# A change to a kernel

A Trainium2 kernel in raw Bass. Each change is traced through the code before it is run; then its result is given, and at the end why.

## The inputs

From the reference program:

~~~python
D_MODEL = 1024
BATCH = 1
SEQ = 512
DEPTH = 2
N_A_LAYERS = DEPTH // 2
N_B_LAYERS = DEPTH - N_A_LAYERS
SSM_GROUP = 16
SSM_GROUPS = D_MODEL // SSM_GROUP
SSM_STATE = 64
SSM_CHUNK = 128
DT_MIN = 1e-3
DT_MAX = 1e-1
HEAD_DIM = 64
N_HEADS = D_MODEL // HEAD_DIM
N_KV_HEADS = N_HEADS // 4
GQA_GROUP = N_HEADS // N_KV_HEADS
WINDOW = 128
ATTN_BLOCK = 128
ROPE_THETA = 500000.0
ROT_DIM = HEAD_DIM // 4
D_FF = 4 * D_MODEL
PLE_DIM = 256
RMS_EPS = 1e-6
NEG_INF = -1e30
RET_HEADS = 8
RET_DK = 64
RET_DV = 128
RET_CHUNK = 128
CONV_W = 1024
CONV_K = 3
MLA_HEADS = 8
MLA_NOPE = 128
MLA_ROPE = 64
MLA_DV = 128
Q_LORA = 384
KV_LORA = 256
ROPE_BASE = 10000.0
EPS = 1e-6
N_EVEN = (DEPTH + 1) // 2
N_ODD = DEPTH // 2
RET_QK = RET_HEADS * RET_DK
RET_V = RET_HEADS * RET_DV
EVEN_SPLITS = (RET_QK, RET_QK, RET_V, RET_V, CONV_W, CONV_W, CONV_W, CONV_W)
EVEN_IN = sum(EVEN_SPLITS)
EVEN_MIX = RET_V + CONV_W
MLA_QK = MLA_NOPE + MLA_ROPE
MLA_V = MLA_HEADS * MLA_DV
def setup_inputs(seed=0):
    out = dict(first_inputs(seed))
    for name, value in second_inputs(seed + 1).items():
        if name != "x":
            out[name + "_2"] = value
    return out
def setup_inputs(seed=0):
    import zlib
    import numpy as np
    out = dict(_drawn_inputs(seed))
    spreads = {}
    factors = {'norm_mix': 3.442,
     'ssm_lambda_re': 8.0,
     'kv_norm': 5.161,
     'attn_sinks': 3.323,
     'norm_ple': 8.0,
     'post_norm_2': 2.852,
     'even_conv_b_2': 8.0,
     'ret_gn_2': 5.016,
     'q_a_norm_2': 8.0,
     'kv_a_norm_2': 4.708}
    for name, (base, spread) in spreads.items():
        noise = np.random.default_rng([zlib.crc32(name.encode()), seed]).standard_normal(out[name].shape)
        drawn = base * np.exp(spread * noise) if base else spread * noise
        out[name] = __import__('jax').numpy.asarray(drawn.astype(out[name].dtype))
    for name, factor in factors.items():
        out[name] = (out[name] * factor).astype(out[name].dtype)
    return out
~~~

## The kernel

This version passes the check below. Parts that the changes do not touch are left out, as marked.

~~~python
from contextlib import ExitStack
import numpy as np
import concourse.bass as bass
from concourse import mybir
F32 = mybir.dt.float32
FR = mybir.dt.float32r
I32 = mybir.dt.int32
ALU = mybir.AluOpType
ACT = mybir.ActivationFunctionType
AX_X = mybir.AxisListType.X
P = 128
TOK = 512
# ... lines 13 to 28 left out
NB = TOK // P
# ... lines 30 to 38 left out
PHASES = [
# ... lines 40 to 43 left out
    ("gate1", 8, 1), ("even", 56, 1), ("eout", 16, 1), ("odd", 6, 1), ("qb", 6, 2), ("kvb", 4, 4), ("mgate", 8, 1), ("oout", 8, 1),
]
N_OUT = {"eout": 8}
S0, SEG0, OUT0, NSTR, SEGS = {}, {}, {}, {}, {}
_s = _g = _o = 0
for _name, _n, _k in PHASES:
    S0[_name], SEG0[_name], OUT0[_name], NSTR[_name], SEGS[_name] = _s, _g, _o, _n, _k
# ... lines 51 to 62 left out
for _name, _n in [("ident", P), ("perm1", P), ("perm2", P), ("ones", P), ("half", 1),
                  ("eps", 1), ("halfpi", 1), ("sgn", 1), ("nsgn", 1), ("turn", 1), ("round", 1), ("inv", 1), ("gam", 4), ("zeta", RH), ("chunk", NC)]:
# ... lines 65 to 94 left out
def program(nc, a):
    with ExitStack() as top:
# ... lines 97 to 100 left out
        ps = top.enter_context(nc.psum_tensor("ps", [P, 8, 512], F32))
# ... lines 102 to 153 left out
        cols = area(main, "cols", [P, 64])
# ... lines 155 to 207 left out
        seg_done = sem("seg_done")
        evac = sem("evac")
# ... lines 210 to 228 left out
        v_bank, v_scale = sem("v_bank"), sem("v_scale")
# ... lines 230 to 240 left out
        tok_sq, tok_eps, tok_root, tok_inv = sem("tok_sq"), sem("tok_eps"), sem("tok_root"), sem("tok_inv")
# ... lines 242 to 260 left out
        eps = C("eps")
# ... lines 262 to 292 left out
        def toeplitz(eng, half, lags):
            eng.wait_ge(kst_ready, half + 1)
            eng.wait_ge(t_zero, 1)
            for t in lags:
                eng.dma_start(T[GH * (ST - 1 - t):P, half, GH * t:GH * (t + 1), :], kst[0:GH * (t + 1), half, :, :]).then_inc(toep[half], 16)
# ... lines 298 to 308 left out
        def token_block(half, n):
            return h[:, 4 * half:4 * half + 4, n * P:(n + 1) * P], ytok[:, n, half * TOK:(half + 1) * TOK].rearrange("p (m f) -> p m f", f=P)
        def by_token(x):
            return x.rearrange("p (c t) -> p c t", t=ST)
        def stats(un, k):
            return cols[:, 8 * (un % SLOTS1) + 2 * k:8 * (un % SLOTS1) + 2 * k + 2]
        def pair_stats(pair, k):
            s0 = 2 * pair % SLOTS1
            return cols[:, 8 * s0:8 * (s0 + 2)].rearrange("p (s k) -> p s k", s=2)[:, :, 2 * k:2 * k + 2]
        MX, NG, SUM, RC = range(4)
        finpre, eps2 = cols[:, 0:KT], cols[:, KT:KT + 1]
        tok_std, tok_rstd = cols[:, 48:48 + NB], cols[:, 48 + NB:48 + 2 * NB]
        acc2 = cu[:, 2:]
        v_rstd = cols[:, 56:56 + NB]
        tok_sum, tok_bias = (cols[:, 32:32 + NB], cols[:, 36:36 + NB]), cols[:, 40:40 + NB]
# ... lines 324 to 326 left out
        def _(sp):
# ... lines 328 to 384 left out
            def swaps_behind(t):
# ... lines 386 to 388 left out
                elif 1 < t - S0["q"] < KT:
                    m = t - S0["q"]
                    swap(2 + m, q1[:, m, :], 8, OUT0["q"] + m + 1)
                elif 0 <= t - S0["even"] < KT:
                    m = t - S0["even"]
                    swap(10 + m, (q2 if m < 4 else k2)[:, m % 4, :], 32, OUT0["even"] + m + 1)
                elif t == S0["even"] + KT + 3:
# ... lines 396 to 403 left out
            def ple_back(layer, first, seg):
                sp.wait_ge(seg_done, seg)
# ... lines 406 to 419 left out
            ple_back(0, P0, SEG0["glu"] + 16)
# ... lines 421 to 427 left out
            ple_back(1, P1, SEG0["wo"] + 8)
# ... lines 429 to 480 left out
        def _(act):
# ... lines 482 to 485 left out
            def split_strip(t, seg, slot=None, turn=None):
# ... lines 487 to 489 left out
                if not isinstance(seg, int) or seg > 0:
                    act.wait_ge(seg_done, seg)
                nc.scalar.activation(whi[:, slot, :], raw[:, slot, :], ACT.Copy).then_inc(hi_ready, 1)
            def ahead(name, l):
                t = S0[name] + l + LEAD
                if t < NS:
                    split_strip(t, SEG0[name] + SEGS[name] * l)
            def ahead_loop(name, i, j):
                t = S0[name] + j + LEAD
                split_strip(None, SEG0[name] + SEGS[name] * j + SEGS[name] * RING * i, t % RING, t // RING + 1 + i)
# ... lines 500 to 510 left out
            def root(n, bias=eps):
                nrm[0] += 1
                act.wait_ge(nrm_ps, nrm[0])
                nc.scalar.activation(std[:, :], ps[:, NRM, :], ACT.Sqrt, bias=bias, scale=1.0 / n).then_inc(nrm_std, 1)
# ... lines 515 to 553 left out
            def transposed(sl):
                for half in range(2):
                    act.wait_ge(et_ps, 2 * sl + half + 1)
                    nc.scalar.copy(ET[:, 4 * half:4 * half + 4, :], ps[:, 2 + half, :].rearrange("p (g n) -> p g n", g=4)).then_inc(et_sb, 1)
# ... lines 558 to 578 left out
            nc.scalar.activation(ssum[:, 1, :], ssum[:, 0, :], ACT.Sqrt, bias=eps, scale=1.0 / D).then_inc(std_x, 1)
# ... lines 580 to 626 left out
            def gelu(half):
                pair, b = half // 2, half % 2
                act.wait_ge(y_ps, half + 1)
                if pair >= 2:
                    act.wait_ge(yt_ps, pair - 1)
                nc.scalar.activation(yt[:, pair % 2, :, 4 * b:4 * b + 4, :], ps[:, half, :].rearrange("p (g t h) -> p t g h", g=4, t=ST),
# ... lines 633 to 658 left out
            nc.scalar.activation(rsin[:, :], rsin[:, :], ACT.Sin, scale=C("half"))
            answer(nc.scalar.activation(rcos[:, :], rcos[:, :], ACT.Sin, bias=C("halfpi"), scale=-1.0))
            for m in range(KT):
# ... lines 662 to 665 left out
                act.wait_ge(seg_done, SEG0["glu"] + 2 * m + 1)
# ... lines 667 to 670 left out
            def mlp(layer):
                root(D)
                for kind, c in (("up", 0), ("up", 1), ("down", 0), ("up", 2), ("down", 1), ("up", 3), ("down", 2), ("down", 3)):
# ... lines 674 to 683 left out
                    elif c < CHUNKS - 1:
# ... lines 685 to 693 left out
            def gate(layer):
# ... lines 695 to 710 left out
                if layer == 1:
                    act.wait_ge(seg_done, SEG0["even"])
# ... lines 713 to 716 left out
            act.wait_ge(seg_done, SEG0["kv"])
# ... lines 718 to 773 left out
            nc.scalar.activation(sq[:, :], ps[:, SX, :], ACT.Sqrt, bias=eps, scale=1.0 / D).then_inc(nrm_std, 1)
            for l in range(2, 8):
                ahead("even", l)
            def values(name, half, dst, turn, seg):
                if half == 0:
                    act.wait_ge(evac, OUT0[name] + 8)
                    act.wait_ge(v_scale, turn + 1)
                for n in range(NB):
                    if n < NB - 1:
                        act.wait_ge(v_bank, (NB - 1) * (2 * turn + half) + n + 1)
                    else:
                        act.wait_ge(seg_done, seg)
                    nc.scalar.activation(dst[:, n, half * TOK:(half + 1) * TOK], ps[:, (OUT0[name] + 8 + NB * half + n) % RING, :], ACT.Copy,
                                         scale=v_rstd[:, n:n + 1]).then_inc(evac, 1)
            for l in range(8):
                ahead("even", 8 + l)
                if l % 4 == 3:
                    values("even", l // 4, v2, 0, SEG0["even"] + 8 + l + 1)
# ... lines 792 to 803 left out
                ahead("even", 24 + 4 * t + 1)
                if t % 2:
                    root(P)
                    head_squares(2 * jp + 1)
                ahead("even", 24 + 4 * t + 2)
                asked()
                answer(nc.scalar.activation(cy[:, :], cu[:, 0:TOK], ACT.Identity, bias=gain("cb", t), scale=gain("cw", t)))
                if t % 2:
                    act.wait_ge(r_out, 2 * jp + 1)
                    root(P)
                ahead("even", 24 + 4 * t + 3)
                act.wait_ge(evac, E0 + 24 + 4 * t + 4)
                answer(nc.scalar.activation(sg[:, :], ev[:, 0, :], ACT.Silu))
                asked()
                high("A", t, cy[:, :])
            act.wait_ge(seg_done, SEG0["eout"])
            for hh in range(RH):
                act.wait_ge(r_out, hh + 1)
                high("C", hh, sgr[:, hh, :])
            for m in range(KT):
                ahead("eout", 2 * m)
                ahead("eout", 2 * m + 1)
                if m < KT - 1:
                    act.wait_ge(evac, OUT0["eout"] + m + 1)
                    answer(nc.scalar.activation(sq[:, :], ybuf[:, m, :], ACT.Square))
            nrm[0] += 1
            act.wait_ge(seg_done, SEG0["eout"] + 2 * KT)
            act.wait_ge(ssq_ready, nrm[0])
            nc.scalar.activation(sq[:, :], ps[:, (OUT0["eout"] + KT - 1) % RING, :], ACT.Square).then_inc(last_sq, 1)
            act.wait_ge(nrm_ps, nrm[0])
            nc.scalar.activation(tok_std, ps[:, SZ, 0:NB], ACT.Sqrt, bias=eps, scale=1.0 / D).then_inc(nrm_std, 1)
            act.dma_start(cm[:, :], a["cm"]).then_inc(in_cm, 16)
            ahead("odd", 0)
            for m in range(KT):
                asked()
                high("A", m, h[:, m, :], gain("pre1", m))
                if m >= 2:
                    act.wait_ge(sq_used, m - 1)
                nc.scalar.activation(squares[m % 2][:, :], h[:, m, :], ACT.Square).then_inc(sq_made, 1)
            root(D)
            O0 = OUT0["odd"]
            for m in range(5):
                ahead("odd", 1 + m)
                act.wait_ge(evac, O0 + 1 + m + 1)
                high("L", m, kn[:, m, :], gain("qa", m) if m < 3 else gain("kva", m - 3))
                answer(nc.scalar.activation(ev[:, 0, :] if m == 4 else sq[:, :], kn[:, m, :], ACT.Square))
                if m == 3:
                    root(QL)
            for l in range(NSTR["qb"]):
                ahead("qb", l)
            root(KL)
            for l in range(NSTR["kvb"]):
                ahead("kvb", l)
                if l >= 2:
                    values("kvb", l - 2, v3, 1, SEG0["kvb"] + 4 * (l + 1))
            def exp3(un):
                n, q0 = (un % NB + 1) * P, 8 * (un % SLOTS)
                asked()
                answer(nc.scalar.activation(sm3[:, un % SLOTS, 0:n], sm3[:, un % SLOTS, 0:n], ACT.Exp, bias=cols[:, q0 + 1:q0 + 2],
                                            scale=MSCALE, accum_out=cols[:, q0 + 2:q0 + 3]))
            def gates(m):
                act.wait_ge(evac, OUT0["mgate"] + m + 1)
                nc.scalar.activation(sg3[:, m, :], sg3[:, m, :], ACT.Silu).then_inc(silu_done, 1)
            exp3(0)
            exp3(1)
            for un in range(U3):
                n = (un % NB + 1) * P
                if un + 2 < U3:
                    exp3(un + 2)
                act.wait_ge(pt_ps, U1 + un + 1)
                nc.scalar.copy(ev[:, un % 2, 0:n], ps[:, 2 + un % 2, 0:n]).then_inc(pt_ready, 1)
                if un % NB == 0 and un:
                    gates(un // NB - 1)
                if un % NB == 1 and un > NB:
                    act.wait_ge(o_out, un // NB)
                    high("C", un // NB - 1, sg[:, :])
                if un % NB == 2:
                    ahead("mgate", un // NB)
            act.wait_ge(sc_ps, PAIRS + U3)
            act.dma_start(post1, a["post1"].partition_broadcast(P)).then_inc(in_post, 16)
# ... lines 884 to 889 stand in the diff
            for l in range(8):
                ahead("oout", l)
                if l % 4 < 3:
                    continue
                half = l // 4
                for n in range(NB):
                    if n < NB - 1:
                        act.wait_ge(v_bank, (NB - 1) * (4 + half) + n + 1)
                    else:
                        act.wait_ge(seg_done, SEG0["oout"] + l + 1)
                    nc.scalar.activation(sm3[:, n, :], ps[:, (OUT0["oout"] + NB * half + n) % RING, :], ACT.Square,
                                         accum_out=tok_sum[half][:, n:n + 1]).then_inc(tok_sq, 1)
                    if half:
                        act.wait_ge(tok_eps, 1)
                        act.wait_ge(tok_sq, NB + n + 1)
                        nc.scalar.activation(tok_std[:, n:n + 1], tok_sum[1][:, n:n + 1], ACT.Sqrt, bias=tok_bias[:, n:n + 1], scale=1.0 / D).then_inc(tok_root, 1)
                        if n:
                            scaled_half(n - 1)
            scaled_half(NB - 1)
            assert xs[0] == XT["oo"] + 8
        @block.tensor
        def _(pe):
            nrm = [0]
            def product(slot, k, bank, xh, xl, first, last):
                w = slice(k * P, (k + 1) * P)
                out = ps[:, bank, :]
                nc.tensor.matmul(out, whi[:, slot, w], xh, start=first, stop=False)
                nc.tensor.matmul(out, whi[:, slot, w], xl, start=False, stop=False)
                return nc.tensor.matmul(out, wlo[:, slot, w], xh, start=False, stop=last)
            def short_strip(name, l, per, k_tiles, x, xt, x0=0, banks=None, low=x_lo):
                slot = (S0[name] + l) % RING
                pe.wait_ge(lo_ready, S0[name] + l + 1)
                for q in range(per):
                    o = OUT0[name] + per * l + q
                    bank = o % RING if banks is None else banks[q]
                    if o >= RING:
                        pe.wait_ge(evac, o - RING + 1)
                    for k in range(k_tiles):
                        pe.wait_ge(low, xt + x0 + k + 1)
                        last = product(slot, q * k_tiles + k, bank, X[x][0][:, x0 + k, :], X[x][1][:, x0 + k, :], k == 0, k == k_tiles - 1)
                    last.then_inc(seg_done, 1)
            pe.wait_ge(in_d, 32)
            pe.wait_ge(in_cst, 32)
            def transpose_inputs(sl):
                pe.wait_ge(e_ready, sl + 1)
                for half in range(2):
                    if sl:
                        pe.wait_ge(et_sb, 2 * sl - 1 + half)
                    for g in range(4):
                        last = nc.tensor.transpose(ps[:, 2 + half, g * P:(g + 1) * P], E[:, sl % 2, 4 * half + g, :], C("ident"))
                    last.then_inc(et_ps, 1)
            def kernel_products(sl, first, end):
                for g in range(first, end):
                    gg = sl * SG + g
                    last = nc.tensor.matmul(ps[:, gg // 32, gg % 32 * GH:(gg % 32 + 1) * GH], E[:, sl % 2, g, :], bC[:, 0, gg * GH:(gg + 1) * GH],
                                            start=True, stop=True)
                if end == SG:
                    last.then_inc(e_used, 1)
            def ple_product(i):
                layer, m = 1 - i // KT, i % KT
                pe.wait_ge(in_p, 32)
                pe.wait_ge(in_pw[layer], 32)
                if i == 0:
                    pe.wait_ge(ss_x, 1)
                if i >= 3:
                    pe.wait_ge(ple_sb, i - 2)
                weights = (raw[:, m // 4, :], late_w[m // 4])[layer]
                for k in range(2):
                    w = m % 4 * 2 + k
                    last = nc.tensor.matmul(ps[:, PLE_BANK[i % 3], :], weights[:, w * P:(w + 1) * P], raw[:, 2 + layer, k * TOK:(k + 1) * TOK],
                                            start=(k == 0), stop=(k == 1))
                last.then_inc(ple_ps, 1)
            pe.wait_ge(sq_x, 1)
            for k in range(GR // SG):
                last = nc.tensor.matmul(ps[:, NRM, :], blk[:, :], S[:, k * SG:(k + 1) * SG, :].rearrange("p g c -> p (g c)"),
                                        start=(k == 0), stop=(k == GR // SG - 1))
            last.then_inc(ss_ps, 1)
            transpose_inputs(0)
            for sl in range(NSL):
                pe.wait_ge(et_sb, 2 * sl + 2)
# ... lines 970 to 1027 left out
            def glu_part(l, first, end):
# ... lines 1029 to 1034 left out
                if end == KT:
                    last.then_inc(seg_done, 1)
# ... lines 1037 to 1042 left out
            def strip(name, l, j, x, xt, step=1, each=None):
# ... lines 1044 to 1052 left out
                last.then_inc(seg_done, 1)
            def first_strips(name, n, x, xt, step=1, each=None):
                pe.wait_ge(lo_ready, S0[name] + n)
                pe.wait_ge(evac, OUT0[name] + n - RING)
                for k in range(KT):
                    pe.wait_ge(x_lo, xt + step * k + 1)
                    for l in range(n):
                        last = product((S0[name] + l) % RING, k, (OUT0[name] + l) % RING, X[x][0][:, k, :], X[x][1][:, k, :], k == 0, k == KT - 1)
                        if k == KT - 1:
                            last.then_inc(seg_done, 1)
                    if each is not None:
                        each(k)
            def strip_part(name, l, part, x, bank=NRM, ahead=0):
# ... lines 1066 to 1071 left out
                if part == 3:
                    last.then_inc(seg_done, 1)
# ... lines 1074 to 1077 left out
            def odd_strips():
                pe.wait_ge(lo_ready, S0["odd"] + 2)
                pe.wait_ge(evac, OUT0["odd"] + 2 - RING)
                for k in range(KT):
# ... lines 1082 to 1089 left out
                    for slot, out in at:
                        last = nc.tensor.matmul(out, whi[:, slot, w], xl, start=False, stop=(k == KT - 1))
                        if k == KT - 1:
                            last.then_inc(seg_done, 1)
# ... lines 1094 to 1156 left out
            def query_half(m, half, part):
                strip_part("q", m, 2 * half + part, "C", QB[m % 2], 1)
# ... lines 1159 to 1188 left out
            def out_part(l, k):
# ... lines 1190 to 1196 left out
                if k == KT - 1:
                    last.then_inc(seg_done, 1)
# ... lines 1199 to 1208 left out
            for pair in range(PAIRS):
                m, half = 2 + (pair + 1) // 2, (pair + 1) % 2
                if pair % 2 == 1 and pair + 2 < PAIRS:
                    scores1(pair + 2)
                if m < KT:
                    query_half(m, half, 0)
# ... lines 1215 to 1228 left out
                if m < KT:
                    query_half(m, half, 1)
# ... lines 1231 to 1249 left out
            def value_strip(name, l, half, x, x0, tiles, first, last, o0=8, xt=None):
                slot = (S0[name] + l) % RING
                pe.wait_ge(lo_ready, S0[name] + l + 1)
                for n in range(NB):
                    o = OUT0[name] + o0 + NB * half + n
                    if xt is not None and half == 0:
# ... lines 1256 to 1265 left out
                    if n == NB - 1:
                        done.then_inc(seg_done, SEGS[name])
                    elif last:
                        done.then_inc(v_bank, 1)
# ... lines 1270 to 1307 left out
            for l in range(32):
# ... lines 1309 to 1312 left out
                elif l % 8 == 2:
                    ret_keys_values(jp)
                elif l % 8 == 3:
                    ret_out(jp, 0)
                elif l % 8 == 4:
                    norm(sq[:, :])
                    ret_out(jp, 1)
                elif l % 8 == 5:
                    norm(sq[:, :])
            with pe.Fori(0, 2) as i:
                for j in range(8):
# ... lines 1324 to 1332 left out
                    last.then_inc(seg_done, 1)
# ... lines 1334 to 1391 left out
            for l in range(8):
                value_strip("oout", l, l // 4, "C", l % 4 * 2, 2, l % 4 == 0, l % 4 == 3, 0, XT["oo"])
        @block.vector
        def _(dve):
# ... lines 1396 to 1494 left out
            def outputs(sl):
# ... lines 1496 to 1504 left out
                elif sl >= 4:
# ... lines 1506 to 1554 left out
            def out_ready(name, o, ends=1):
                dve.wait_ge(seg_done, SEG0[name] + ends * (o + 1))
# ... lines 1557 to 1630 left out
            def mlp(layer):
                root()
                for kind, c in (("up", 0), ("up", 1), ("down", 0), ("up", 2), ("down", 1), ("up", 3), ("down", 2), ("down", 3)):
                    name = f"{kind}{layer}_{c}"
                    if kind == "up":
                        x = X[HIDDEN[layer][c % 2]]
                        with dve.Fori(0, 8 // RING) as i:
                            for j in range(RING):
                                o = RING * i + j
                                dve.wait_ge(seg_done, SEG0[name] + o + 1)
# ... lines 1641 to 1644 left out
                    elif c < CHUNKS - 1:
                        with dve.Fori(0, 8 // RING) as i:
                            for j in range(RING):
                                o = RING * i + j
                                dve.wait_ge(seg_done, SEG0[name] + o + 1)
# ... lines 1650 to 1695 left out
            dve.wait_ge(seg_done, SEG0["kv"])
# ... lines 1697 to 1879 left out
                if m >= 2:
                    dve.wait_ge(to_act, asks[0] - 1)
                ch.link(V.scalar_tensor_tensor(ev[:, m % 2, :], ybuf[:, m, :], gain("post0", m), ps[:, SY, :], ALU.mult, ALU.mult))
            block_output(0)
            for m in range(KT):
                ask(V.tensor_tensor(h[:, m, :], h[:, m, :], ev[:, m % 2, :], ALU.add))
                if m + 1 < KT:
                    block_output(m + 1)
                dve.wait_ge(to_act, asks[0])
                low("A", m, h[:, m, :], gain("pre1", m))
            root()
            scaled("odd", 0, kr)
            start_sum()
            for m in range(5):
                scaled("odd", 1 + m, kn[:, m, :])
                if m == 4:
                    root(sg)
                answered()
                if m < 3:
                    add_square(m == 2)
                low("L", m, kn[:, m, :], gain("qa", m) if m < 3 else gain("kva", m - 3))
                if m == 1:
                    V.tensor_tensor(ev[:, 0, :], kr[:, :], rcos[:, :], ALU.mult)
                    dve.wait_ge(rope_ps, 4)
                    ch.link(V.tensor_tensor(ev[:, 1, :], ps[:, SX, :], rsin[:, :], ALU.mult))
                    for b in range(2):
                        r, z = slice(64 * b, 64 * b + 64), slice(64 - 64 * b, 128 - 64 * b)
                        V.memset(krz[z, b, :], 0.0)
                        last = V.tensor_tensor(krz[r, b, :], ev[r, 0, :], ev[r, 1, :], ALU.add)
                    last.then_inc(rope_done, 1)
            V.tensor_tensor(acc[:, :], sq[:, :], ev[:, 0, :], ALU.add).then_inc(ssq_ready, 1)
            dve.wait_ge(rope_done, 19)
            for o in range(12):
                scaled("qb", o, qn[:, o, :] if o < 8 else qr[:, o - 8, :], by=sg)
            root(sq)
            dve.wait_ge(x_lo, xs[0])
            for l in range(NSTR["kvb"]):
                for o in range(4 * l, min(4 * l + 4, 8)):
                    scaled("kvb", o, kn[:, o, :], by=sq)
                if l == 0:
                    token_columns(sq[:, :], ev[:, 0, :])
                    dve.wait_ge(v_scale, 2)
                rotate_by(4 + l, qr[:, l, :], qr[:, l, :], ps[:, SX + l % 2, :], rcos[:, :], rsin[:, :], ev[:, 0, :], ev[:, 1, :])
                dve.wait_ge(rope_done, 20 + l)
            dve.wait_ge(evac, OUT0["mgate"])
            dve.wait_ge(in_cm, 16)
            def masked_max3(un):
                n, q0 = (un % NB + 1) * P, 8 * (un % SLOTS)
                dve.wait_ge(sc_ps, PAIRS + un + 1)
                V.tensor_tensor(sm3[:, un % SLOTS, 0:n], ps[:, un % 2, 0:n], cm[:, TOK - n:TOK], ALU.add).then_inc(sc_out, 1)
                dve.wait_ge(sc_out, PAIRS + un + 1)
                ch.link(V.tensor_reduce(cols[:, q0:q0 + 1], sm3[:, un % SLOTS, 0:n], AX_X, ALU.max))
                ask(V.tensor_scalar(cols[:, q0 + 1:q0 + 2], cols[:, q0:q0 + 1], -MSCALE, None, ALU.mult))
            def normed3(un):
                n, q0 = (un % NB + 1) * P, 8 * (un % SLOTS)
                answered()
                ch.link(V.reciprocal(cols[:, q0 + 3:q0 + 4], cols[:, q0 + 2:q0 + 3]))
                V.tensor_scalar(sm3[:, un % SLOTS, 0:n], sm3[:, un % SLOTS, 0:n], cols[:, q0 + 3:q0 + 4], None, ALU.mult).then_inc(p_ready, 1)
            def gated(hh):
                dve.wait_ge(o_ps, KT + hh + 1)
                dve.wait_ge(silu_done, 8 + hh + 1)
                V.tensor_tensor(sg[:, :], ps[:, SX + hh % 2, :], sg3[:, hh, :], ALU.mult).then_inc(o_out, 1)
            masked_max3(0)
            masked_max3(1)
            for un in range(U3):
                if un + 2 < U3:
                    if un + 2 >= SLOTS:
                        dve.wait_ge(pt_ps, U1 + un + 3 - SLOTS)
                    masked_max3(un + 2)
                normed3(un)
                if un % NB == 1 and un > NB:
                    gated(un // NB - 1)
                if un % NB == 2 and un > NB:
                    low("C", un // NB - 1, sg[:, :])
                if un % NB == NB - 1:
                    dve.wait_ge(h_ps, un // NB + 1)
                    V.tensor_copy(h[:, un // NB, :], ps[:, SZ, :]).then_inc(h_sb, 1)
                    scaled("mgate", un // NB, sg3[:, un // NB, :], at=NRM)
            gated(MH - 1)
            dve.wait_ge(o_out, MH)
# ... lines 1960 to 1966 stand in the diff
            V.tensor_scalar(tok_bias, tok_sum[0], 1.0 / D, EPS, ALU.mult, ALU.add).then_inc(tok_eps, 1)
            for n in range(NB):
                token_output(1, n)
                dve.wait_ge(tok_root, n + 1)
                V.reciprocal(tok_rstd[:, n:n + 1], tok_std[:, n:n + 1]).then_inc(tok_inv, 1)
                dve.wait_ge(tok_inv, n + 1)
                dve.wait_ge(evac, OUT0["oout"] + NB + n + 1)
                x, y = token_block(1, n)
                V.scalar_tensor_tensor(y, y, tok_rstd[:, n:n + 1], x, ALU.mult, ALU.add).then_inc(fin, 1)
            assert xs[0] == XT["oo"] + 8
        return nc
def constants():
    f = np.float32
    cst = np.zeros((P, NCC), f)
    cst[:, CC["ident"]] = np.eye(P)
    cst[:, CC["ones"]] = 1.0
    m1, m2 = (np.zeros((P, P), f) for _ in range(2))
    for m, n in ((m1, 8), (m2, 32)):
        for b in (0, 64):
            for d in range(n):
                m[b + d + n, b + d], m[b + d, b + d + n] = 1.0, 1.0
    cst[:, CC["perm1"]], cst[:, CC["perm2"]] = m1, m2
    cst[:, CC["half"]] = np.where(np.arange(P) % 64 < 32, -1.0, 1.0)[:, None]
    cst[:, CC["eps"]] = EPS
    cst[:, CC["halfpi"]] = np.pi / 2
    cst[:, CC["sgn"]] = np.where(np.arange(P) < 64, 1.0, -1.0)[:, None]
    cst[:, CC["nsgn"]] = -cst[:, CC["sgn"]]
    cst[:, CC["turn"]] = 2 * PI_IN * cst[:, CC["sgn"]]
    cst[:, CC["round"]] = ROUND
    cst[:, CC["chunk"]] = np.arange(NC)[None, :]
    inv = (f(10000.0) ** (-np.arange(0, MR, 2, dtype=f) / f(MR))).astype(f)
    cst[:, CC["inv"]] = inv[np.arange(P) % 32][:, None]
    lg = np.log1p(-np.exp2(-5.0 - np.arange(RH)))
    k = np.arange(P)
    cst[:, CC["zeta"]] = np.exp(lg[None, :] * (P - 1.0 - k[:, None])) * RDK ** -0.5
    for j in range(4):
        cst[:, CC["gam"].start + j] = np.exp(lg[2 * j + (k >= 64)] * P)
    rel = k[None, :] - k[:, None]
    rmask = np.where(rel[:, None, :] >= 0, np.exp(lg[None, :, None] * np.maximum(rel, 0)[:, None, :]), 0.0) * RDK ** -0.5
    xi = np.stack([np.exp(lg[2 * j + (k >= 64)][:, None] * (k[None, :] + 1.0)) for j in range(4)], 1)
    inv1 = (f(500000.0) ** (-np.arange(0, 16, 2, dtype=f) / f(16))).astype(f)
    ang = (np.arange(TOK, dtype=f)[None, :] * inv1[:, None]).astype(f)
    rope1 = np.zeros((P, 2, TOK), f)
    rope1[:, 0] = 1.0
    for b in (0, 64):
        for q in (0, 8):
            rope1[b + q:b + q + 8, 0], rope1[b + q:b + q + 8, 1] = np.cos(ang), (1.0 if q else -1.0) * np.sin(ang)
    kj, qi = np.arange(256)[None, :], k[:, None] + P
    band = (kj <= qi) & (qi - kj < WIN)
    gen, first = np.where(band, 0.0, NEG), np.where(band & (kj >= P), 0.0, NEG)
    cm = np.zeros((P, TOK), f)
    cm[:, TOK - P:] = np.where(k[None, :] <= k[:, None], 0.0, NEG)
    blk = (k[:, None] // GH == k[None, :] // GH).astype(f)
    return {"cst": cst, "rmask": rmask.astype(f), "xi": xi.astype(f), "rope1": rope1, "msk1": np.stack([first, gen, gen], 1).astype(f),
            "cm": cm, "blk": blk}
def strips_of(w, k_tiles=KT):
    K, M = w.shape
    per = KT // k_tiles
    b = w.reshape(k_tiles, P, M // P // per, per, P).transpose(2, 1, 3, 0, 4).reshape(M // P // per, P, per * k_tiles * P)
    return b if b.shape[2] == D else np.concatenate([b, np.zeros(b.shape[:2] + (D - b.shape[2],), w.dtype)], 2)
def value_strips(w, k_tiles):
    K, M = w.shape
    return w.reshape(K // P // k_tiles, k_tiles, P, M // TOK, TOK).transpose(3, 0, 2, 1, 4).reshape(-1, P, k_tiles * TOK)
def layouts(v):
    consts = constants()
    heads = [(2 * j + b) * GQA + g for j in range(2) for g in range(GQA) for b in range(2)]
    hc = (np.array(heads)[:, None] * HD + np.arange(HD)[None, :]).ravel()
    w = {}
    glu = strips_of(v["ssm_w_glu"][0])
    w["glu"] = np.stack([glu[8:], glu[:8]], 1).reshape(16, P, D)
    for i in range(2):
        for c in range(CHUNKS):
            w[f"up{i}_{c}"] = strips_of(v["w_up"][i][:, c * D:(c + 1) * D])
            w[f"down{i}_{c}"] = strips_of(v["w_down"][i][c * D:(c + 1) * D])
        w[f"gate{i}"] = strips_of(v["w_ple_gate"][i])
    w["kv"] = np.concatenate([strips_of(v["w_k"]), strips_of(v["w_v"])])
    w["q"] = strips_of(v["w_q"][0][:, hc])
    w["wo"] = strips_of(v["w_o"][0][hc])
    ein = strips_of(v["even_w_in_2"][0])
    w["even"] = np.concatenate([ein[:8], value_strips(v["even_w_in_2"][0][:, D:2 * D], 2), ein[16:24], np.stack([ein[32:40], ein[40:48], ein[24:32], ein[48:56]], 1).reshape(32, P, D)])
# ... lines 2047 to 2057 left out
    w["oout"] = value_strips(v["odd_w_out_2"][0], 2)
    def cols(x):
# ... lines 2060 to 2064 left out
    gpack = np.concatenate([cols(g[n]) if n != "sink" else np.broadcast_to(v["attn_sinks"][0][heads][None, :], (P, 16)) for n in GC], 1)
# ... lines 2066 to 2098 left out
~~~

## The check

Each version is built for the chip and then run in the instruction-level simulator with its race detector on. The run must end, and the outputs must be finite and agree with the reference within bounds. A version can fail by a data race, a semaphore race, a deadlock, NaN or inf, wrong values, a read of memory that it has not written, or a refusal by the build. The simulator fills memory that was never written with NaN and refuses most reads of bytes that still belong to an earlier tile.

## Change 1, to the kernel above

~~~diff
--- before.py
+++ after.py
@@ -884,6 +884,7 @@
             gates(MH - 1)
             act.wait_ge(o_out, MH)
             high("C", MH - 1, sg[:, :])
+            nc.scalar.activation(cols[:, 44:45], eps, ACT.Sqrt)
             def scaled_half(n):
                 act.wait_ge(tok_inv, n + 1)
                 nc.scalar.activation(ytok[:, n, 0:TOK], ytok[:, n, 0:TOK], ACT.Copy, scale=tok_rstd[:, n:n + 1]).then_inc(y_scaled, 1)
@@ -1960,7 +1961,12 @@
             low("C", MH - 1, sg[:, :])
             dve.wait_ge(in_post, 16)
             def token_output(half, n):
-                dve.wait_ge(tok_sq, NB * half + n + 1)
+                if half == 0:
+                    dve.wait_ge(tok_sq, n + 1)
+                elif n < NB - 1:
+                    dve.wait_ge(v_bank, (NB - 1) * 5 + n + 1)
+                else:
+                    dve.wait_ge(seg_done, SEG0["oout"] + 8)
                 V.tensor_tensor(ytok[:, n, half * TOK:(half + 1) * TOK], bank("oout", NB * half + n), post1[:, half * TOK:(half + 1) * TOK], ALU.mult).then_inc(evac, 1)
             for n in range(NB):
                 token_output(0, n)
~~~

### Trace

1. Hunks in order.
   - Hunk 1, ScalarE: a new `nc.scalar.activation(cols[:, 44:45], eps, ACT.Sqrt)`. It writes one SBUF column, reads the constant `eps`, and has no increment.
   - Hunk 2, VectorE `token_output`: half 0 still waits on `tok_sq`. Half 1 now waits on `v_bank` 16, 17, 18 and then `seg_done` at `SEG0["oout"] + 8`. It touches the oout PSUM banks, `ytok`, `post1` and `evac`.

2. Is column 44 live? The tail names `tok_sum` 32:40, `tok_bias` 36:40 (the half-1 sums and the bias share a range by the slices, settled in step 3), `tok_std` 48:52 and `tok_rstd` 52:56. None holds 44. `exp3`, `masked_max3` and `normed3` use offsets q0 to q0+3 with q0 a multiple of 8, so 40 to 43 at nearest. `stats` with k = SUM covers 44:46 if slot 5 exists, but that is the first attention, whose results feed everything before `act.wait_ge(o_out, MH)`. No printed line reads 44 afterwards. The source is an SBUF column already used by ScalarE as a Sqrt bias, and the output is SBUF fp32, so the operands are legal. The instruction looks like an early table load; it closes harmlessly.

3. Correction on the columns: `tok_sum` is the pair `(cols[:, 32:36], cols[:, 36:40])` and `tok_bias` is `cols[:, 40:44]`, because NB = 512 // 128 = 4. The ranges are disjoint and 44 is the first column past the bias. Step 2's conclusion stands.

4. Are the new thresholds right? `value_strip` gives `v_bank` one increment for n = 0, 1, 2 on a last strip, and `seg_done` on n = 3. ScalarE's `values` uses `(NB - 1) * (2 * turn + half) + n + 1`, so turns 0 and 1 account for 12. Oout half 0 gives 13 to 15, half 1 gives 16 to 18. VectorE's `(NB - 1) * 5 + n + 1` gives 16, 17, 18. Strip l = 7 makes the eighth `seg_done` of oout. The matmul results are complete at each wait, with the increment on the matmul, so neither a hang nor a read before the PE write arises.

5. Can a later sum be read early? `tok_bias` is computed after `token_output(0, 3)`, which still waits for `tok_sq` 4, so `tok_sum[0]` is complete. For half 1, ScalarE waits `tok_sq` NB + n + 1 before the Sqrt, and VectorE waits `tok_root` n + 1 before the reciprocal. `evac` is waited before `y` is reread. The values remain ordered. ScalarE's Square writes `sm3`, VectorE writes `ytok`, so SBUF outputs do not meet. An early `evac` in half 1 releases no printed PE write, since strip 7 ends the PE program.

6. What did the removed wait also do? Half 1, n = 0. ScalarE:
   `act.wait_ge(v_bank, (NB - 1) * (4 + half) + n + 1)`, that is 16, then a Square of `ps[:, (OUT0["oout"] + NB * half + n) % RING, :]`.
   VectorE: `dve.wait_ge(v_bank, ...)` at 16, then a `tensor_tensor` of `bank("oout", NB * half + n)`. The definition of `bank` is left out; its argument is the same output index, and the multiplied value must be that same product.
   Both engines therefore read 512 columns on 128 partitions of one bank, released by the same increment. Does anything order them? Before, `tok_sq` 5 came from the Square's completion, so VectorE followed ScalarE. Now nothing lies between.

7. Could VectorE be late enough? Its earlier work is `token_output(0, 3)` and a four-column `tensor_scalar`, both possible as soon as half 0's banks are squared. PE still has strips 4 to 7 to run before `v_bank` 16. VectorE then sits at the wait, as does ScalarE after half 0's Squares, so both start together. For n = 1 the waits are both 17 and for n = 2 both 18; VectorE may be held by `tok_root`, but no line orders its next read against the next Square. For n = 3 both wait on the same `seg_done` value.

8. Are two reads harmless? The Trainium skill's page "PSUM — Partial Sum Buffer" says no: ScalarE read with VectorE read on one bank and quadrant raises `PSUM_COLLISION`, and the colliding readers mostly get wrong data. Different banks or quadrants would be clean, but all four quadrants of one bank are read here.

9. Half 0 keeps `dve.wait_ge(tok_sq, n + 1)`, so its bank reads stay serialized, and PE reuse of those banks follows `evac`, which follows both readers.

10. Ranking: the unordered pair of bank reads in half 1 stands first, met at n = 0. The table-load line, thresholds and statistics chain are sound. No deadlock, unwritten read or build refusal is seen. The residual doubt is whether the detector counts read against read; in that case the arithmetic would come out right. The forecast is a PSUM bank conflict.

Verdict before the run: it fails with a data race (chance of passing: 23 in 100).

### Result

The version failed with a data race.

~~~text
PsumBankConflict: PSUM bank conflict (core 0): Activation READ(ps) and the earlier DVE READ(ps) both use PSUM bank 2, partitions 0-31, and nothing orders them: the earlier instruction is DVE instruction #1240 and engine Activation is only synchronized with DVE instructions through #1238.
Prior Instruction I-14436 : DVE TensorTensor wait:S[v_bank]>=16 out=[dt.float32@v3_set+512:[[4096, 128], [1, 512]]] in=[dt.float32@ps_set+1024:[[4096, 128], [1, 512]], dt.float32@qr_set+512:[[2048, 128], [1, 512]]] op=AluOpType.mult  update:S[evac]++1
Current Instruction I-3355 : ACT Activation wait:S[v_bank]>=16 out=[dt.float32@sm3_set:[[2048, 128], [1, 512]], dt.float32@cols_set+36:[[64, 128], [1, 1]]] in=[dt.float32@ps_set+1024:[[4096, 128], [1, 512]], 0, 1, 0] func=ActivationFunctionType.Square  update:S[tok_sq]++1
~~~

## Trying a fix

Step 6 found it: VectorE's product and ScalarE's Square, both waiting `v_bank` 16, read bank 2 unordered; ScalarE is synchronized only through DVE #1238, not #1240. The repair must order the reads for all four n; waiting for `evac` before Square keeps VectorE's early start.

~~~diff
--- before.py
+++ after.py
@@ -899,4 +899,6 @@
                     else:
                         act.wait_ge(seg_done, SEG0["oout"] + l + 1)
+                    if half:
+                        act.wait_ge(evac, OUT0["oout"] + NB + n + 1)
                     nc.scalar.activation(sm3[:, n, :], ps[:, (OUT0["oout"] + NB * half + n) % RING, :], ACT.Square,
                                          accum_out=tok_sum[half][:, n:n + 1]).then_inc(tok_sq, 1)
~~~

Each half-1 Square now follows the completed VectorE product of the same bank. The risk is a cycle: VectorE's next product waits for `tok_root`, which needs only the current Square, whose `evac` increment has already been issued. The next `evac` increment also comes after ScalarE's wait, so it cannot race. Earlier release of the bank is harmless because no later PE write follows. A hidden fault elsewhere remains a small risk. Chance of passing: 93 in 100.

The patched version passed the check.

The run confirms that the added `evac` wait orders both half-1 reads for all four n; the patched version was not run on a chip. It cures the fault. Each half-1 Square now follows its product and, because VectorE runs in order, the VectorE work before that product; for n above 0 that includes the previous block's reciprocal and `scalar_tensor_tensor`. The forecast's "needs only the current Square" is false: the Sqrt behind `tok_root` also waits for `tok_eps` 1, already issued by VectorE, so no cycle arises.

## Why change 1 failed

The deciding rule comes from the Trainium skill's page "PSUM — Partial Sum Buffer": two engines may not access one bank and quadrant at the same time, reads against reads included. Before the change, VectorE's `tok_sq` wait protected half 1, although the multiply reads nothing that the Square writes. On a chip, two such reads that overlap raise `PSUM_COLLISION` and mostly return wrong data, and the shared release makes an overlap likely; this kernel was not run on one.

The trace in hindsight. Step 6 decided it, and step 8 supplied the rule that read against read counts.

Step 2 is false in "the half-1 sums and the bias share a range": `tok_bias` is `cols[:, 40:40 + NB]`, 40 to 43, as step 3 corrects. The recounts in step 4 hold: 3 increments per half over two halves and two turns give 12, so half 0 of oout gives 13 to 15 and half 1 gives 16 to 18.

The message settles step 10's doubt about whether the detector counts two reads, and step 6's guess about the left-out `bank`: both instructions read the same PSUM address. Step 2's slot counts and step 9's PE waits rest on left-out lines. Step 7 is loose in "strips 4 to 7 to run before `v_bank` 16": that increment comes at n = 0 of strip 7, before the strip ends, which changes nothing in the argument. The trace named no second fault, and the patched version met none in the check.

To carry over. When a wait on another engine's completion is replaced by an earlier wait on the producing matmul, check whether that engine also reads or writes the same PSUM bank and quadrant. Accesses there by two different engines, two reads included, still need an order, in either direction.
